# A change to a kernel

A Trainium2 kernel in raw Bass. Each change is traced through the code before it is run; then its result is given, and at the end why.

## The inputs

From the reference program:

~~~python
D_MODEL = 1024
BATCH = 1
SEQ = 1024
DEPTH = 2
N_EVEN = (DEPTH + 1) // 2
N_ODD = DEPTH // 2
LRU_WIDTH = 512
LRU_BLOCKS = 8
LRU_BLOCK = LRU_WIDTH // LRU_BLOCKS
LRU_CONV = 4
LRU_C = 8.0
MLA_HEADS = 8
Q_LORA = 256
KV_LORA = 128
QK_NOPE = 64
QK_ROPE = 32
V_HEAD = 64
ROPE_THETA = 10000.0
Q_BLOCK = 128
EVEN_IN = 2 * LRU_WIDTH + Q_LORA + KV_LORA + QK_ROPE
EVEN_MIX = LRU_WIDTH + MLA_HEADS * V_HEAD
M_HEADS = 4
M_QK = 128
M_V = 256
M_CHUNK = 64
GATE_CAP = 15.0
ODD_IN = 2 * M_HEADS * M_QK + 2 * M_HEADS * M_V + 2 * M_HEADS
ODD_MIX = M_HEADS * M_V
D_FF = 2816
FFN_CONV = 3
EPS = 1e-6
kernel_name = "hybrid_rglru_mla_mlstm_convffn"
~~~

The reference program's inputs, by name, type and shape:

~~~text
x: float32 [1, 1024, 1024]
positions: int32 [1, 1024]
e_norm_g: float32 [1, 1024]
e_w_in: float32 [1, 1024, 1440]
e_lru_conv_w: float32 [1, 4, 512]
e_lru_conv_b: float32 [1, 512]
e_lru_w_a: float32 [1, 8, 64, 64]
e_lru_b_a: float32 [1, 8, 64]
e_lru_w_x: float32 [1, 8, 64, 64]
e_lru_b_x: float32 [1, 8, 64]
e_lru_lambda: float32 [1, 512]
e_q_norm_g: float32 [1, 256]
e_w_qb: float32 [1, 256, 768]
e_kv_norm_g: float32 [1, 128]
e_w_kvb: float32 [1, 128, 1024]
e_w_out: float32 [1, 1024, 1024]
o_norm_g: float32 [1, 1024]
o_w_in: float32 [1, 1024, 3080]
o_b_igate: float32 [1, 4]
o_b_fgate: float32 [1, 4]
o_out_norm_g: float32 [1, 1024]
o_w_out: float32 [1, 1024, 1024]
f_norm_g: float32 [2, 1024]
f_w_up: float32 [2, 1024, 5632]
f_conv_w: float32 [2, 3, 5632]
f_conv_b: float32 [2, 5632]
f_w_down: float32 [2, 2816, 1024]
final_norm_g: float32 [1024]
~~~

## The kernel

This version passes the check below. Parts that the changes do not touch are left out, as marked.

~~~python
from contextlib import ExitStack
import numpy as np
import concourse.bass as bass
from concourse import mybir
ALU = mybir.AluOpType
ACT = mybir.ActivationFunctionType
F32 = mybir.dt.float32
F32R = mybir.dt.float32r
I32 = mybir.dt.int32
AX_X = mybir.AxisListType.X
P = 128
D = 1024
S = 1024
HALF = 512
KT = D // P
TT = S // P
EPS = 1e-6
LRU_W = 512
LRU_T = LRU_W // P
Q_LORA = 256
KV_LORA = 128
HEADS = 8
NOPE, ROPE, VH = 64, 32, 64
QK = NOPE + ROPE
QK_SCALE = float(QK) ** -0.5
MH, MQK, MV = 4, 128, 256
MVA = MV + 2
GATE_CAP = 15.0
D_FF = 2816
FT = D_FF // P
FG = FT // 2
RING = 4
STAGE = 2
# ... lines 34 to 40 left out
TILES = T_FFN1 + 3 * FT
# ... lines 42 to 48 left out
NPAR = _n
C_ID, C_ONE, C_TRI, C_MASKQ, C_MASKS, C_ROPE = 0, P, 2 * P, 3 * P, 4 * P, 5 * P
NCON = 5 * P + 8
TWO_PI = 2.0 * np.pi
# ... lines 53 to 55 left out
MAGIC = 12582912.0
SIN_MAX = 3.1415925
BIG = 1e30
class Chain:
    def __init__(self, eng, sem):
        self.eng, self.sem, self.n, self.shift = eng, sem, 0, 0
    def link(self, ins):
        ins.then_inc(self.sem, 1)
        self.n += 1
        self.eng.wait_ge(self.sem, self.shift + self.n)
    def add(self, ins):
        ins.then_inc(self.sem, 1)
        self.n += 1
        return self.n
    def wait(self, n):
        self.eng.wait_ge(self.sem, self.shift + n)
    def enter(self, i, per):
        self.shift, self.start, self.per = i * per, self.n, per
    def leave(self, count):
        assert self.n - self.start == self.per, (self.n - self.start, self.per)
        self.n += self.per * (count - 1)
        self.shift = 0
def build(nc, wt, xt, pos, par, con, wqb, wkvb, wlru, wg, spill, out, upto=4):
    with ExitStack() as ctx:
        def psum(name, shape):
            return ctx.enter_context(nc.psum_tensor(name, shape, F32))
        sems = {}
        def sem(name):
            if name not in sems:
                sems[name] = ctx.enter_context(nc.semaphore(name))
            return sems[name]
        base = -(-nc.sbuf_base // 32) * 32
        room = (nc.sbuf_usable_end - base) // 32 * 32 - 32
        ctx.enter_context(nc.sbuf_tensor("arena", [P, room // 4], F32))
        KB = 1024
        def at(name, off, shape, dt=F32):
            size = int(np.prod(shape[1:])) * 4
            assert off + size <= room, (name, off, size, room)
            return nc.alloc_sbuf_tensor_at(name, shape, dt, offset=base + off)
# ... lines 95 to 100 left out
        cons = at("cons", c0, [P, NCON])
# ... lines 102 to 127 left out
        qh = at("qh", sh + 16 * KB, [P, 2, S])
        kh = at("kh", sh + 24 * KB, [P, 2, S])
        rt1 = at("rt1", sh + 32 * KB, [P, S])
        rt2 = at("rt2", sh + 36 * KB + 32, [P, S])
        x0 = sh + 41 * KB
        lat = at("lat", x0, [P, 3, S])
        posi = at("posi", x0, [P, S], I32)
        kpe = at("kpe", x0 + 12 * KB, [P, S])
        tab = at("tab", x0 + 16 * KB, [P, S])
# ... lines 137 to 139 left out
        wkvb_s = at("wkvb_s", x0 + 28 * KB, [P, 1024])
        wh = at("wh", x0 + 32 * KB, [P, 2, 3 * P])
        hid_hi = at("hid_hi", sh + 32 * KB, [P, 2, S], F32R)
        hid_lo = at("hid_lo", sh + 40 * KB, [P, 2, S], F32R)
# ... lines 144 to 150 left out
        kT = at("kT", q1 + 16 * KB, [P, MH, S])
        sigo = at("sigo", q1, [P, 2, HALF])
        m1 = q1 + 32 * KB
        cst = at("cst", m1, [P, MH, MVA])
# ... lines 155 to 177 left out
        assert nw + 15 * KB + 512 + MH * MV * 4 <= sh
        ident = cons[:, C_ID:C_ID + P]
        ones = cons[:, C_ONE:C_ONE + P]
        tri = cons[:, C_TRI:C_TRI + P]
        maskq = cons[:, C_MASKQ:C_MASKQ + P]
        masks = cons[:, C_MASKS:C_MASKS + P]
        std, rstd = small[:, 0:8], small[:, 8:16]
        eps = small[:, 16:17]
        lcoef, lexp = small[:, 20:24], small[:, 80:84]
        l0, l1, l2, l3 = small[:, 24:28], small[:, 28:32], small[:, 32:36], small[:, 36:40]
        nmax, rsum, rinv = small[:, 40:42], small[:, 84:88], small[:, 44:46]
        mss, mden, mrd, mt2, msd, mrs, msc = (small[:, 48 + 4 * n:52 + 4 * n] for n in range(7))
        one_col = ones[:, 0:1]
        order = [6, 7, 0, 1, 4, 5, 2, 3]
        turns = [(4, 6, 2), (5, 0, 2), (7, 2, 4)]
        groups_before = [sum(1 if q < 4 else 2 for q in order[:k]) for k in range(TT)]
        group_parity = [g % 2 for g in groups_before]
        def groups_of(qt):
            return [(a, min(4, qt + 1 - a)) for a in range(0, qt + 1, 4)]
        def pcol(name, i, n=1):
            return pars[:, _cols[name] + i:_cols[name] + i + n]
        ps = psum("ps", [P, 8, HALF])
        all_tokens = [slice(s * HALF, (s + 1) * HALF) for s in range(2)]
        w_landed = [sem(f"w_landed{n}") for n in range(STAGE)]
        w_hi, w_ready, w_used = sem("w_hi"), sem("w_ready"), sem("w_used")
        x_in = [sem(f"x_in{k}") for k in range(KT)]
        x_second = [sem(f"x_second{k}") for k in range(KT)]
        half_done = sem("half_done")
        block = ctx.enter_context(nc.Block())
        @block.sync
        def _(sp):
            sp.dma_start(cons[:], con).then_inc(sem("const_in"), 16)
            sp.dma_start(pars[:], par).then_inc(sem("const_in"), 16)
            def load(t, n, round_):
                if n is not None:
                    sp.wait_ge(w_ready, n)
                sp.dma_start(stage[:, round_, :], wt[bass.ds(t * P, P), :]).then_inc(w_landed[round_], 16)
# ... lines 215 to 232 left out
        def _(pool):
            def split(r, landed, hi_count, used):
                slot, st = r % RING, r % STAGE
                pool.wait_ge(w_landed[st], landed)
                if used is not None:
                    pool.wait_ge(w_used, used)
                nc.gpsimd.tensor_tensor(whi[:, slot, :], stage[:, st, :], one_col.to_broadcast([P, 1024]),
                                        ALU.mult).then_inc(w_hi, 1)
                pool.wait_ge(w_hi, hi_count)
                nc.gpsimd.tensor_tensor(wlo[:, slot, :], stage[:, st, :], whi[:, slot, :].bitcast(F32),
                                        ALU.subtract).then_inc(w_ready, 1)
# ... lines 244 to 251 left out
            def rc(n):
                return cons[rows, C_ROPE + n:C_ROPE + n + 1]
# ... lines 254 to 260 left out
            ch.link(nc.gpsimd.tensor_scalar(ang, ang, rc(2), SIN_MAX, ALU.add, ALU.min))
            nc.gpsimd.tensor_scalar(ang, ang, -SIN_MAX, None, ALU.max).then_inc(sem("angles"), 1)
            pool.wait_ge(sem("angles"), 1)
            with pool.Fori(1, TILES // RING) as i:
                for r in range(RING):
# ... lines 266 to 272 left out
        def units(name):
            tiles = small_norms.get(name, KT)
            if name in tile_by_tile:
                return [(k, s) for k in range(tiles) for s in range(2)]
            return [(k, s) for s in range(2) for k in range(tiles)]
        def nbase(name, kind):
            before = norms[:norms.index(name)]
            wide = [n for n in before if n not in small_norms]
            return {"sq": sum(len(units(n)) for n in before), "acc": 2 * (KT - 2) * len(wide),
                    "half": 2 * len(before), "piece": 2 * KT * len(wide)}[kind]
        def sq_count(name, k, s):
            return nbase(name, "sq") + units(name).index((k, s)) + 1
        def acc_count(name, k, s):
            return nbase(name, "acc") + [u for u in units(name) if 1 <= u[0] <= KT - 2].index((k, s)) + 1
        def pe_sums(pe, name, s, squares):
            bank = norm_banks[name][s]
            def add(src, first, last):
                for c in range(4):
                    mm = nc.tensor.matmul(ps[:, bank, c:c + 1], src[:, (4 * s + c) * P:(4 * s + c + 1) * P], one_col,
                                          start=first and c == 0, stop=last, skip_group_check=True)
                return mm
# ... lines 294 to 303 left out
        def pe_spread(pe, name, s, dg):
            pe.wait_ge(sem("norm_diag"), nbase(name, "half") + s + 1)
            nc.tensor.matmul(ps[:, norm_banks[name][s], :], ones, dg[:, all_tokens[s]],
                             start=True, stop=True).then_inc(sem("norm_bc"), 1)
        def act_square(act, name, k, s, src, squares):
            scale = float(small_norms.get(name, KT)) ** -0.5 * float(P) ** -0.5
            if k >= 2:
                act.wait_ge(sem("norm_acc"), acc_count(name, max(1, k - 2), s))
            nc.scalar.activation(squares[:, k % 2, all_tokens[s]], src[:, all_tokens[s]], ACT.Square,
                                 scale=scale).then_inc(sem("norm_sq"), 1)
        def act_std(act, name, s):
            act.wait_ge(sem("norm_mean"), nbase(name, "half") + s + 1)
            nc.scalar.activation(std[:, 4 * s:4 * s + 4], ps[:, norm_banks[name][s], 0:4], ACT.Sqrt,
                                 bias=eps).then_inc(sem("norm_std"), 1)
        def act_squares(act, name, ready, std_at=None):
            for n, (k, s) in enumerate(units(name)):
                ready(k, s)
                act_square(act, name, k, s, hT[:, k, :], sq)
                if n == std_at:
                    act_std(act, name, 0)
        def act_round(act, name, std_0=False):
            if std_0:
                act_std(act, name, 0)
            for n in range(2 * KT):
                if n == 1:
                    act_std(act, name, 1)
                act.wait_ge(sem("norm_xn"), nbase(name, "piece") + n + 1)
                nc.scalar.copy(ahi[:, n % KT, all_tokens[n // KT]], xnf[:, n % 2, 0:HALF]
                               ).then_inc(sem("norm_hi"), 1)
        def dve_accumulate(dve, name, k, s):
            dve.wait_ge(sem("norm_sq"), sq_count(name, k, s))
            if k >= 2:
                dve.wait_ge(sem("norm_acc"), acc_count(name, k - 1, s))
            nc.vector.tensor_tensor(acc[:, all_tokens[s]], (sq[:, 0, :] if k == 1 else acc)[:, all_tokens[s]],
                                    sq[:, k % 2, all_tokens[s]], ALU.add).then_inc(sem("norm_acc"), 1)
        def dve_diagonal(dve, ch, name, s, dg):
            dve.wait_ge(sem("norm_std"), nbase(name, "half") + s + 1)
            ch.link(nc.vector.reciprocal(rstd[:, 4 * s:4 * s + 4], std[:, 4 * s:4 * s + 4]))
            nc.vector.tensor_tensor(dg[:, all_tokens[s]].rearrange("p (c t) -> p c t", c=4),
                                    ident.unsqueeze(1).to_broadcast([P, 4, P]),
                                    rstd[:, 4 * s:4 * s + 4].unsqueeze(2).to_broadcast([P, 4, P]),
                                    ALU.mult).then_inc(sem("norm_diag"), 1)
        def dve_norm(dve, ch, name, gain):
            work = [(n % KT, all_tokens[n // KT]) for n in range(2 * KT)]
            def lo(n):
                k, tok = work[n]
                dve.wait_ge(sem("norm_hi"), nbase(name, "piece") + n + 1)
                nc.vector.tensor_tensor(alo[:, k, tok], xnf[:, n % 2, 0:HALF], ahi[:, k, tok].bitcast(F32),
                                        ALU.subtract).then_inc(sem("norm_ready"), 1)
# ... lines 353 to 364 left out
            lo(len(work) - 1)
        def spread_banks(bank):
            return ps[:, bank:bank + 2, :].rearrange("p a b -> p (a b)")
        def product3(bank, wcols, slot, rhs_k, k_first, k_last, tok):
            hi, lo = whi[:, slot, wcols], wlo[:, slot, wcols]
            nc.tensor.matmul(bank, hi, rhs_k[0][:, tok], start=k_first, stop=False)
            nc.tensor.matmul(bank, hi, rhs_k[1][:, tok], start=False, stop=False)
            return nc.tensor.matmul(bank, lo, rhs_k[0][:, tok], start=False, stop=k_last)
        def m_tile(pe, t, slot, banks, evac=None, xn=None):
            pe.wait_ge(w_ready, t + 1)
            for s in range(2):
                if evac is not None:
                    evac(s)
                for k in range(KT):
                    if xn is not None:
                        xn(k, s)
                    mm = product3(ps[:, banks[s], :], slice(k * P, (k + 1) * P), slot,
                                  (ahi[:, k, :], alo[:, k, :]), k == 0, k == KT - 1,
                                  slice(s * HALF, (s + 1) * HALF))
                mm.then_inc(half_done if s == 0 else w_used, 1)
        def normed_tiles(pe, t, name, count=2):
            pe.wait_ge(w_ready, t + count)
            for s in range(2):
                for k in range(KT):
                    if s == 0 and k == 4:
                        pe_spread(pe, name, 1, diag)
                    pe.wait_ge(sem("norm_ready"), nbase(name, "piece") + s * KT + k + 1)
                    for n in range(count):
                        mm = product3(ps[:, 2 * n + s, :], slice(k * P, (k + 1) * P), (t + n) % RING,
                                      (ahi[:, k, :], alo[:, k, :]), k == 0, k == KT - 1, all_tokens[s])
                        if k == KT - 1:
                            mm.then_inc(half_done if s == 0 else w_used, 1)
        def pe_mlp(pe, L, t0, next_norm):
            up_read, added = sem(L + "up_read"), sem(L + "added")
            def up(t, slot, n, gv):
                m_tile(pe, t, slot, (2 * gv, 2 * gv + 1),
                       lambda s: pe.wait_ge(up_read, n * 4 + 2 * gv + s - 3))
# ... lines 402 to 421 left out
            def pair(t, tm, g, last=False):
                for gv in range(2):
                    up(t + gv, (tm + gv) % RING, g * 2 + 1, gv)
                if not last:
                    for gv in range(2):
                        up(t + 2 + gv, (tm + 2 + gv) % RING, g * 2 + 2, gv)
                d = 2 if last else 4
                down(t + d, ((tm + d) % RING, (tm + d + 1) % RING), g, last)
# ... lines 430 to 436 left out
        def half_base(t):
            n = t
            for a, b in ((T_L1_V, T_L1_V + 8),):
                n -= max(0, min(t, b) - a)
            for f in (T_FFN0, T_FFN1):
                if t >= f + 3 * FT:
                    n -= FT
            return n
        def act_mlp(act, ch, L, t0):
            hb = half_base(t0)
            def evac(n, t, gv, first=False):
                buf = upg if gv == 0 else upv
                if not first:
                    act.wait_ge(sem(L + "conv"), n * 2 + gv - 1)
                for s in range(2):
                    if s == 0:
                        act.wait_ge(half_done, n * 2 + (hb + gv + 1))
                    else:
                        act.wait_ge(w_used, t + gv + 1)
                    nc.scalar.copy(buf[:, 2 + s * HALF:2 + (s + 1) * HALF],
                                   ps[:, 2 * gv + s, :]).then_inc(sem(L + "up_read"), 1)
            def finish(n, j, down=None):
                act.wait_ge(sem(L + "conv"), n * 2 + 2)
                nc.scalar.activation(cvg[:, :], cvg[:, :], ACT.Silu).then_inc(sem(L + "silu"), 1)
                act.wait_ge(sem(L + "prod"), n + 1)
                if down is not None:
                    act.wait_ge(w_used, down)
                nc.scalar.copy(hid_hi[:, j, :], cvv[:, :]).then_inc(sem(L + "hid_hi"), 1)
            def pair(t, g, last=False):
                for gv in range(2):
# ... lines 467 to 491 left out
                def w(i):
                    return pars[:, bass.ds(n * 8 + (col + gv * 4 + i), 1)]
# ... lines 494 to 503 left out
            def conv(n, gv):
                for i in range(3):
                    conv_step(n, gv, i)
            def prod(n):
                dve.wait_ge(sem(L + "silu"), n + 1)
                nc.vector.tensor_tensor(cvv[:, :], cvg[:, :], cvv[:, :], ALU.mult).then_inc(sem(L + "prod"), 1)
            def lo(n, j):
                dve.wait_ge(sem(L + "hid_hi"), n + 1)
                nc.vector.tensor_tensor(hid_lo[:, j, :], cvv[:, :], hid_hi[:, j, :].bitcast(F32),
                                        ALU.subtract).then_inc(sem(L + "hid"), 1)
                dve.wait_ge(sem(L + "hid"), n + 1)
# ... lines 515 to 573 left out
        def m_tiles(pe, t0, count, read, ready):
            with pe.Fori(0, count // 4) as i:
                for b in range(4):
                    m_tile(pe, i * 4 + (t0 + b), (t0 + b) % RING, (2 * (b % 2), 2 * (b % 2) + 1),
                           lambda s: pe.wait_ge(read, i * 8 + (2 * b + s + 1)),
                           ready if b == 0 else None)
# ... lines 580 to 594 left out
        def _(pe):
# ... lines 596 to 603 left out
            with pe.Fori(0, LRU_T // 2) as i:
                for jj in range(2):
# ... lines 606 to 614 left out
                    for g in range(2):
                        for s in range(2):
                            nc.tensor.matmul(ps[:, 4 + 2 * g + s, :], wlfix[:, jj, g * P:(g + 1) * P],
                                             xc[:, s * HALF:(s + 1) * HALF], start=True, stop=True
                                             ).then_inc(sem("lru_pre"), 1)
            t = 2 * LRU_T
# ... lines 621 to 632 left out
            for s in range(2):
                pe_sums(pe, "nq", s, sqb)
            for s in range(2):
                pe_spread(pe, "nq", s, diagb)
            pe.wait_ge(sem("wb_in"), 32)
            pe.wait_ge(sem("kv_normed"), 1)
            wv = wkvb_s[:, :].rearrange("p (h e) -> p h e", h=HEADS)[:, :, NOPE:NOPE + VH]
            for c in range(TT):
                if c >= 2:
                    pe.wait_ge(sem("v_read"), c - 1)
                nc.tensor.matmul(ps[:, 2 + c % 2, :], lat[:, 2, c * P:(c + 1) * P], wv,
                                 start=True, stop=True).then_inc(sem("v_mm"), 1)
            def project(h, par, part):
                if part == 0:
                    pe.wait_ge(sem("wh_in"), h * 3 + 3)
                pe.wait_ge(sem("proj_read"), h * 4 + part)
                s = part % 2
                tok = slice(s * HALF, (s + 1) * HALF)
                if part < 2:
                    for k in range(2):
                        mm = nc.tensor.matmul(ps[:, 0, :], wh[:, par, k * P:(k + 1) * P], lat[:, k, tok],
                                              start=(k == 0), stop=(k == 1))
                else:
                    mm = nc.tensor.matmul(ps[0:NOPE, 0, :], wh[:, par, 2 * P:2 * P + NOPE], lat[:, 2, tok],
                                          start=True, stop=True)
                mm.then_inc(sem("proj"), 1)
            def scores(h, par, k, step):
                qt = order[k]
                if k == 0:
                    pe.wait_ge(sem("proj_read"), h * 4 + 4)
                if not isinstance(step, int) or step >= 2:
                    pe.wait_ge(sem("probs"), (step - 1) + 1)
                b = 1 + 2 * (k % 2)
                n = (qt + 1) * P
                for a in range(0, n, HALF):
                    w = min(HALF, n - a)
                    mm = nc.tensor.matmul(ps[:, b + a // HALF, 0:w], qh[0:QK, par, qt * P:(qt + 1) * P],
                                          kh[0:QK, par, a:a + w], start=True, stop=True)
                mm.then_inc(sem("scores"), 1)
            def transpose(k, step, grp):
                pe.wait_ge(sem("probs"), step + 1 + 1)
                for n, (a, w) in enumerate(groups_of(order[k])):
                    pe.wait_ge(sem("pt_read"), grp + n + 1)
                    for kb in range(a, a + w):
                        mm = nc.tensor.transpose(ps[:, 5 + (group_parity[k] + n) % 2, (kb - a) * P:(kb - a + 1) * P],
                                                 pbuf[:, k % 2, kb * P:(kb + 1) * P], ident)
                    mm.then_inc(sem("pt"), 1)
            def weigh(h, k, step, grp):
                pe.wait_ge(sem("o_read"), step + 1)
                qt = order[k]
                o = ps[:, 7, 0:VH]
                for n, (a, w) in enumerate(groups_of(qt)):
                    pe.wait_ge(sem("pt_read"), (grp + (n + 2)) + 1)
                    for kb in range(a, a + w):
                        mm = nc.tensor.matmul(o, ptb[:, k % 2, kb * P:(kb + 1) * P],
                                              vtok[:, kb, bass.ds(h * VH, VH)], start=(kb == 0), stop=(kb == qt),
                                              skip_group_check=True)
                mm.then_inc(sem("o"), 1)
            def turn(p, n, last):
                _, first, blocks = turns[n]
                done = max(order.index(b) for b in range(first, first + blocks))
                pe.wait_ge(sem("o_read"), (p * 16 + (8 + done + 1)) + 1)
                if n == 0:
                    pe.wait_ge(sem("proj_read"), p * 8 + (8 if last else 12))
                else:
                    pe.wait_ge(sem("y_read"), p * 3 + n + 1)
                for b in range(blocks):
                    mm = nc.tensor.transpose(ps[:, 0, b * P:(b + 1) * P], opair[:, first + b, :], ident)
                mm.then_inc(sem("yt"), 1)
            def head_pair(p, last=False):
                for i in range(16):
                    par, k = i // 8, i % 8
                    step = p * 16 + i
                    grp = p * 24 + (12 * par + groups_before[k])
                    transpose(k, step, grp)
                    j = i + 2
                    if not (last and j >= 16):
                        scores(p * 2 + j // 8, (j // 8) % 2, j % 8, p * 16 + j)
                    if i == 0:
                        pe.wait_ge(sem("y_read"), p * 3 + 1)
                    if k < 4 and not (last and par == 1):
                        project(p * 2 + par + 1, 1 - par, k)
                    weigh(p * 2 + par, k, step, grp)
                    for n, (slot, _, _) in enumerate(turns):
                        if par == 1 and slot == k:
                            turn(p, n, last)
            pe.wait_ge(sem("v_read"), TT)
            pe.wait_ge(sem("q_normed"), 2)
            pe.wait_ge(sem("kpe_ready"), 1)
            for part in range(4):
                project(0, 0, part)
            for i in range(2):
                scores(0, 0, i, i)
            with pe.Fori(0, HEADS // 2 - 1) as p:
                head_pair(p)
            head_pair(HEADS // 2 - 1, last=True)
            pe.wait_ge(sem("lru_split"), LRU_T)
            pe.wait_ge(sem("y_read"), len(turns) * (HEADS // 2) + 1)
            m_tiles(pe, T_L0_OUT, KT, sem("L0res"), None)
            for s in range(2):
                pe_sums(pe, "F0n", s, sq)
            pe_spread(pe, "F0n", 0, diag)
            pe_mlp(pe, "F0", T_FFN0, "n1")
            def gate_product():
                pe.wait_ge(sem("wg_split"), 1)
                for s in range(2):
                    for k in range(KT):
                        wk, tok = slice(k * P, (k + 1) * P), slice(s * HALF, (s + 1) * HALF)
                        nc.tensor.matmul(ps[:, 4 + s, :], wghi[:, wk], ahi[:, k, tok], start=(k == 0), stop=False)
                        nc.tensor.matmul(ps[:, 4 + s, :], wghi[:, wk], alo[:, k, tok], start=False, stop=False)
                        mm = nc.tensor.matmul(ps[:, 4 + s, :], wglo[:, wk], ahi[:, k, tok], start=False,
                                              stop=(k == KT - 1))
                    mm.then_inc(sem("g_mm"), 1)
            def gates_turn():
                pe.wait_ge(sem("g_in"), 1)
                for c in range(TT):
                    mm = nc.tensor.transpose(ps[:, 6, c * 8:(c + 1) * 8], grow[:, c * P:(c + 1) * P], ident[0:8, 0:8])
                mm.then_inc(sem("g_pre"), 1)
            def gates_sum():
                pe.wait_ge(sem("g_sp"), 1)
                nc.tensor.matmul(ps[:, 5, 0:TT * MH], tri, gsp, start=True, stop=True
                                 ).then_inc(sem("g_cum"), 1)
            def gates_rows():
                pe.wait_ge(sem("g_a"), 2)
                nc.tensor.transpose(ps[0:32, 6, 0:P], ga, ident)
                nc.tensor.transpose(ps[0:32, 6, P:2 * P], gnb, ident).then_inc(sem("g_turned"), 1)
            def gates_ends():
                pe.wait_ge(sem("g_max"), 2)
                nc.tensor.matmul(ps[0:1, 7, 0:32], gAT[0:32, P - 1:P], ident[0:32, 0:32], start=True, stop=True)
                nc.tensor.matmul(ps[0:1, 7, 32:64], g_last, ident[0:32, 0:32], start=True, stop=True
                                 ).then_inc(sem("g_rows"), 1)
            def gates_spread():
                pe.wait_ge(sem("g_m"), 1)
                nc.tensor.matmul(ps[0:32, 7, 64:65], m_row, ones[0:1, 0:1], start=True, stop=True)
                nc.tensor.matmul(ps[:, 7, 128:160], ones[0:1, :], m_row, start=True, stop=True)
                nc.tensor.matmul(ps[:, 7, 160:192], ones[0:1, :], ml_row, start=True, stop=True
                                 ).then_inc(sem("g_spread"), 1)
            def gates_stabilisers():
                pe.wait_ge(sem("g_MT"), 1)
                nc.tensor.transpose(ps[:, 7, 256:288], gMT[0:32, :], ident[0:32, 0:32]).then_inc(sem("g_M"), 1)
# ... lines 773 to 846 left out
            def chunk_turn(c):
                for b in range(2):
                    n = 2 * c + b
                    pe.wait_ge(sem("m_hn"), c + 1)
                    if n >= 1:
                        pe.wait_ge(sem("m_y"), 4 * n)
                    for i in range(4):
                        h, e = 2 * b + i // 2, i % 2
                        mm = nc.tensor.transpose(ps[:, 7, i * P:(i + 1) * P], mhn[:, h, e * P:(e + 1) * P], ident)
                    mm.then_inc(sem("m_turned"), 1)
# ... lines 857 to 875 left out
        def _(act):
# ... lines 877 to 880 left out
            act.dma_start(wlru_s[:], wlru).then_inc(sem("wlru_in"), 16)
            act.dma_start(wkvb_s[:], wkvb).then_inc(sem("wb_in"), 16)
            act.wait_ge(sem("const_in"), 32)
            act.wait_ge(sem("eps_set"), 1)
            act.wait_ge(sem("lam_abs"), 1)
            nc.scalar.activation(l1, l0, ACT.Exp).then_inc(sem("lam_exp"), 1)
            act_squares(act, "n0", lambda k, s: act.wait_ge((x_in, x_second)[s][k], 16), KT + 1)
            act_round(act, "n0")
            def lru_par(j, n):
                return pars[:, bass.ds(j * 8 + (_cols["lru"] + n), 1)]
            act.wait_ge(sem("wlru_in"), 16)
            act.wait_ge(sem("lcoef"), 1)
            act.wait_ge(sem("angles"), 1)
            nc.scalar.activation(tab[64:128, :], lat[64:128, 1, :], ACT.Sin,
                                 scale=cons[64:128, C_ROPE + 3:C_ROPE + 4]).then_inc(sem("tab_ready"), 1)
            with act.Fori(0, LRU_T // 2) as i:
                for jj in range(2):
                    j = i * 2 + jj
                    t = i * 4 + 2 * jj
                    act.wait_ge(sem("lru_pre"), j * 4 + 1)
                    nc.scalar.copy(wlfix[:, jj, :], wlru_s[:, bass.ds(j, 1), :].rearrange("p a b -> p (a b)")
                                   ).then_inc(sem("wlfix_in"), 1)
                    act.wait_ge(sem("xc_ready"), j + 1)
                    act.wait_ge(half_done, t + 1)
                    nc.scalar.copy(xrp[:, 3:3 + HALF], ps[:, 0, :]).then_inc(sem("xr_read"), 1)
                    act.wait_ge(w_used, t + 1)
                    nc.scalar.copy(xrp[:, 3 + HALF:3 + S], ps[:, 1, :]).then_inc(sem("xr_read"), 1)
                    act.wait_ge(sem("ylru"), j + 1)
                    act.wait_ge(w_used, t + 2)
# ... lines 910 to 915 left out
                                         bias=lru_par(j, 6)).then_inc(sem("lru_i"), 1)
                    act.wait_ge(sem("lru_r"), j + 1 + 1)
                    nc.scalar.activation(lc[:, :], lr[:, :], ACT.Exp,
                                         scale=small[:, bass.ds(j + 80, 1)]).then_inc(sem("lru_a"), 1)
                    act.wait_ge(sem("lru_a"), j + 1)
                    nc.scalar.activation(lr[:, :], lr[:, :], ACT.Tanh,
                                         scale=small[:, bass.ds(j + 20, 1)]).then_inc(sem("lru_u"), 1)
                    act.wait_ge(sem("lru_u"), j + 1)
                    nc.scalar.activation(ls[:, :], lr[:, :], ACT.Sqrt).then_inc(sem("lru_sq"), 1)
            t = 2 * LRU_T
            act.wait_ge(sem("lru_pre"), 4 * LRU_T + 1)
            act.dma_start(wqb_s[:], wqb).then_inc(sem("wb_in"), 16)
            act.wait_ge(sem("tab_ready"), 1)
            def latent(n, t, banks):
                act.wait_ge(w_used, t + 1)
                nc.scalar.copy(lat[:, n, :], spread_banks(banks)).then_inc(sem("lat_in"), 1)
            latent(2, t, 0)
            act.wait_ge(sem("lat_in"), 1)
            for s in range(2):
                act_square(act, "nk", 0, s, lat[:, 2, :], sqb)
            latent(0, t + 1, 2)
            for s in range(2):
                act_std(act, "nk", s)
            latent(1, t + 2, 4)
            for k in range(2):
                act.wait_ge(sem("lat_in"), k + 2)
                for s in range(2):
                    act_square(act, "nq", k, s, lat[:, k, :], sqb)
            for s in range(2):
                act_std(act, "nq", s)
            act.wait_ge(w_used, T_L0_OUT)
            for j in range(LRU_T):
                act.wait_ge(sem("ylru"), j + 1 + 1)
                nc.scalar.copy(ahi[:, j, :], ylru[:, j, :]).then_inc(sem("lru_hi"), 1)
            for c in range(TT):
                act.wait_ge(sem("v_mm"), c + 1)
                nc.scalar.copy(vtok[:, c, :], ps[:, 2 + c % 2, :]).then_inc(sem("v_read"), 1)
            act.wait_ge(sem("wb_in"), 32)
            def head_weights(h, par):
                if not isinstance(h, int) or h >= 2:
                    act.wait_ge(sem("proj"), h * 4 - 4)
                for n in range(2):
                    nc.scalar.copy(wh[:, par, n * P:(n + 1) * P],
                                   wqb_s[:, n, bass.ds(h * P, P)]).then_inc(sem("wh_in"), 1)
                nc.scalar.copy(wh[:, par, 2 * P:3 * P], wkvb_s[:, bass.ds(h * P, P)]).then_inc(sem("wh_in"), 1)
            def nope(h, par, part):
                s = part % 2
                tok = slice(s * HALF, (s + 1) * HALF)
                act.wait_ge(sem("proj"), h * 4 + (part + 1))
                if part < 2:
                    nc.scalar.mul(qh[0:NOPE, par, tok], ps[0:NOPE, 0, :], QK_SCALE).then_inc(sem("q_nope"), 1)
                else:
                    nc.scalar.copy(kh[0:NOPE, par, tok], ps[0:NOPE, 0, :]).then_inc(sem("proj_read"), 1)
            def exps(k, step):
                n = (order[k] + 1) * P
                act.wait_ge(sem("nmax"), step + 1)
                b = 1 + 2 * (k % 2)
                sc = ps[:, b:b + 2, :].rearrange("p a b -> p (a b)")[:, 0:n]
                nc.scalar.activation(pbuf[:, k % 2, 0:n], sc, ACT.Exp, bias=nmax[:, k % 2:k % 2 + 1],
                                     accum_out=rsum[:, k % 4:k % 4 + 1]).then_inc(sem("probs"), 1)
            def turned(k, step, grp):
                act.wait_ge(sem("o"), step + 1)
                for n, (a, w) in enumerate(groups_of(order[k])):
                    act.wait_ge(sem("pt"), grp + (n + 1))
                    nc.scalar.copy(ptb[:, k % 2, a * P:(a + w) * P],
                                   ps[:, 5 + (group_parity[k] + n) % 2, 0:w * P]).then_inc(sem("pt_read"), 1)
            def y_hi(p, n):
                _, first, blocks = turns[n]
                act.wait_ge(sem("yt"), (p * 3 + (n + 1)) + 1)
                nc.scalar.copy(ahi[:, bass.ds(p + LRU_T, 1), first * P:(first + blocks) * P].rearrange("p a b -> p (a b)"),
                               ps[:, 0, 0:blocks * P]).then_inc(sem("y_hi"), 1)
            def head_pair(p, last=False):
                for i in range(16):
                    par, k = i // 8, i % 8
                    if not (last and i == 15):
                        exps((i + 1) % 8, p * 16 + (i + 1))
                    turned(k, p * 16 + i, p * 24 + (12 * par + groups_before[k]))
                    for n, (slot, _, _) in enumerate(turns):
                        if par == 1 and k == min(slot + 1, 7):
                            y_hi(p, n)
                    if k < 4 and not (last and par == 1):
                        nope(p * 2 + par + 1, 1 - par, k)
                    if k == 4 and not last:
                        head_weights(p * 2 + par + 2, par)
            act.wait_ge(sem("kpe_in"), 2)
            act.wait_ge(sem("ylru"), LRU_T + 1)
            head_weights(0, 0)
            head_weights(1, 1)
            for part in range(4):
                nope(0, 0, part)
            exps(0, 0)
            with act.Fori(0, HEADS // 2 - 1) as p:
                head_pair(p)
            head_pair(HEADS // 2 - 1, last=True)
            act.wait_ge(sem("o"), 8 * HEADS + 2)
            for k in range(KT):
                act.dma_start(hT[:, k, :], xt[k * P:(k + 1) * P, :]).then_inc(x_in[k], 16)
            act_squares(act, "F0n", lambda k, s: act.wait_ge(sem("L0res"), 2 * k + s + 5))
            act_round(act, "F0n", std_0=True)
            act_mlp(act, ch, "F0", T_FFN0)
            last_added = 2 * KT * (FG - 1) + 4
            act_squares(act, "n1", lambda k, s: act.wait_ge(sem("F0added"), last_added + KT * s + k + 1), KT + 5)
# ... lines 1018 to 1020 left out
            act.wait_ge(sem("wg_in"), 16)
            nc.scalar.copy(wghi[:], wgs[:]).then_inc(sem("wg_hi"), 1)
            hb = half_base(T_L1)
            def head_part(h, qk):
                for s in range(2):
                    if s == 0:
                        act.wait_ge(half_done, hb + 2 * h + qk + 1)
                    else:
                        act.wait_ge(w_used, T_L1 + 2 * h + qk + 1)
                    tok = slice(s * HALF, (s + 1) * HALF)
                    if qk == 0:
                        ins = nc.scalar.mul(qT[:, h, tok], ps[:, s, :], float(MQK) ** -0.5)
                    else:
                        ins = nc.scalar.copy(kT[:, h, tok], ps[:, 2 + s, :])
                    ins.then_inc(sem("l1_read"), 1)
            head_part(0, 0)
            head_part(0, 1)
            act.wait_ge(sem("g_mm"), 2)
            nc.scalar.copy(grow, spread_banks(4)[0:8, :]).then_inc(sem("g_in"), 1)
            head_part(1, 0)
            tv = gt.rearrange("p (c g) -> p c g", c=TT)
            act.wait_ge(sem("g_z"), 1)
            nc.scalar.activation(gt, gz, ACT.Tanh, scale=1.0 / GATE_CAP).then_inc(sem("g_tanh"), 1)
            act.wait_ge(sem("g_tanh"), 1)
            ch.link(nc.scalar.activation(gex.rearrange("p (c g) -> p c g", c=TT), tv[:, :, MH:2 * MH], ACT.Exp,
                                         scale=-GATE_CAP))
            nc.scalar.activation(gsp, gex, ACT.Ln, bias=one_col).then_inc(sem("g_sp"), 1)
            head_part(1, 1)
# ... lines 1049 to 1062 left out
            def stab(c):
                act.wait_ge(sem("m_bc"), c + 1)
                if c >= 2:
                    act.wait_ge(sem("msw"), c - 1)
                for h in range(MH):
                    nc.scalar.activation(mw[:, c % 2, h * P:(h + 1) * P], ps[:, 0, h * P:(h + 1) * P], ACT.Exp,
                                         bias=ga[:, 4 * c + h:4 * c + h + 1], scale=-1.0).then_inc(sem("mw"), 1)
            def squares(c, h):
                act.wait_ge(sem("m_num_read"), 4 * c + h + 1)
                if c + h >= 1:
                    act.wait_ge(sem("m_sq"), 4 * c + h)
                nc.scalar.activation(junk[:], mnum[:, h, 0:MV], ACT.Square,
                                     accum_out=mss[:, h:h + 1]).then_inc(sem("m_sq"), 1)
            act.wait_ge(sem("g_e"), 1)
            stab(0)
            for c in range(TT):
# ... lines 1079 to 1090 left out
                act.wait_ge(sem("m_v"), c + 1)
                nc.scalar.activation(msd, mt2, ACT.Sqrt, bias=eps, scale=1.0 / MV).then_inc(sem("m_sd"), 1)
            hb = half_base(T_L1_O)
            for m in range(KT):
# ... lines 1095 to 1118 left out
        def _(dve):
            ch = Chain(dve, sem("dve_chain"))
# ... lines 1121 to 1155 left out
                    def w(n):
                        return pars[:, bass.ds(j * 8 + (_cols["lru"] + n), 1)]
# ... lines 1158 to 1180 left out
            dve.wait_ge(sem("norm_bc"), nbase("nk", "half") + 2)
            nc.vector.scalar_tensor_tensor(out=lat[:, 2, :], in0=lat[:, 2, :], scalar=pcol("kv_g", 0),
                                           in1=spread_banks(0), op0=ALU.mult, op1=ALU.mult
                                           ).then_inc(sem("kv_normed"), 1)
            dve.wait_ge(w_used, T_L0_OUT)
            dve.wait_ge(sem("tab_ready"), 1)
            a32, b32 = slice(NOPE, QK), slice(QK, P)
            kr = spread_banks(6)
            nc.vector.tensor_tensor(rt1[a32, :], kr[a32, :], tab[a32, :], ALU.mult)
            ch.link(nc.vector.tensor_tensor(rt2[a32, :], kr[b32, :], tab[b32, :], ALU.mult))
            nc.vector.tensor_tensor(kpe[a32, :], rt1[a32, :], rt2[a32, :], ALU.add).then_inc(sem("kpe_ready"), 1)
            for s in range(2):
                dve_diagonal(dve, ch, "nq", s, diagb)
            dve.wait_ge(sem("norm_bc"), nbase("nq", "half") + 2)
            for k in range(2):
                nc.vector.scalar_tensor_tensor(out=lat[:, k, :], in0=lat[:, k, :], scalar=pcol("q_g", k),
                                               in1=spread_banks(4), op0=ALU.mult, op1=ALU.mult
                                               ).then_inc(sem("q_normed"), 1)
            for j in range(LRU_T):
                dve.wait_ge(sem("lru_hi"), j + 1)
                nc.vector.tensor_tensor(alo[:, j, :], ylru[:, j, :], ahi[:, j, :].bitcast(F32),
                                        ALU.subtract).then_inc(sem("lru_split"), 1)
            dve.wait_ge(sem("kpe_ready"), 1)
            dve.wait_ge(sem("lru_split"), LRU_T)
            for par in range(2):
                nc.vector.tensor_copy(kh[a32, par, :], kpe[a32, :]).then_inc(sem("kpe_in"), 1)
            def rotate(h, par, part, per_chain):
                tok = slice(part * HALF, (part + 1) * HALF)
                dve.wait_ge(sem("q_nope"), h * 2 + (part + 1))
                nc.vector.scalar_tensor_tensor(out=rt1[a32, 0:HALF], in0=ps[a32, 0, :], scalar=QK_SCALE,
                                               in1=tab[a32, tok], op0=ALU.mult, op1=ALU.mult)
                ch.link(nc.vector.scalar_tensor_tensor(out=rt2[a32, 0:HALF], in0=ps[b32, 0, :], scalar=QK_SCALE,
                                                       in1=tab[b32, tok], op0=ALU.mult, op1=ALU.mult))
                nc.vector.tensor_tensor(qh[a32, par, tok], rt1[a32, 0:HALF], rt2[a32, 0:HALF], ALU.add
                                        ).then_inc(sem("proj_read"), 1)
            def maxima(k, step):
                n = (order[k] + 1) * P
                b = 1 + 2 * (k % 2)
                sc = ps[:, b:b + 2, :].rearrange("p a b -> p (a b)")
                dve.wait_ge(sem("scores"), step + 1)
                if not isinstance(step, int) or step >= 1:
                    dve.wait_ge(sem("probs"), (step - 1) + 1)
                ch.link(nc.vector.tensor_tensor(sc[:, n - P:n], sc[:, n - P:n], maskq, ALU.add))
                nc.vector.tensor_reduce(nmax[:, k % 2:k % 2 + 1], sc[:, 0:n], AX_X, ALU.max,
                                        negate=True).then_inc(sem("nmax"), 1)
            def outputs(p, par, k, step):
                dve.wait_ge(sem("probs"), step + 1 + 1)
                ch.link(nc.vector.reciprocal(rinv[:, k % 2:k % 2 + 1], rsum[:, k % 4:k % 4 + 1]))
                dve.wait_ge(sem("o"), step + 3)
                if par == 0:
                    dve.wait_ge(sem("yt"), p * 3 + 1)
                nc.vector.tensor_scalar(opair[:, order[k], par * VH:(par + 1) * VH],
                                        ps[:, 7, 0:VH],
                                        rinv[:, k % 2:k % 2 + 1], None, ALU.mult).then_inc(sem("o_read"), 1)
            def y_lo(p, n):
                _, first, blocks = turns[n]
                tok = slice(first * P, (first + blocks) * P)
                dve.wait_ge(sem("y_hi"), p * 3 + (n + 1))
                hi = ahi[:, bass.ds(p + LRU_T, 1), tok].rearrange("p a b -> p (a b)")
                lo = alo[:, bass.ds(p + LRU_T, 1), tok].rearrange("p a b -> p (a b)")
                nc.vector.tensor_tensor(lo, ps[:, 0, 0:blocks * P], hi.bitcast(F32), ALU.subtract
                                        ).then_inc(sem("y_read"), 1)
            def head_pair(p, last=False):
                for i in range(16):
                    par, k = i // 8, i % 8
                    if not (last and i >= 14):
                        maxima((i + 2) % 8, p * 16 + (i + 2))
                    if k < 2 and not (last and par == 1):
                        rotate(p * 2 + par + 1, 1 - par, k, None)
                    outputs(p, par, k, p * 16 + i)
                    for n, (slot, _, _) in enumerate(turns):
                        if par == 1 and k == min(slot + 1, 7):
                            y_lo(p, n)
            for part in range(2):
                rotate(0, 0, part, None)
            for i in range(2):
                maxima(i, i)
            with dve.Fori(0, HEADS // 2 - 1) as p:
                ch.enter(p, 36)
                head_pair(p)
            ch.leave(HEADS // 2 - 1)
            head_pair(HEADS // 2 - 1, last=True)
            dve_out(dve, ch, "L0", T_L0_OUT, 32, "F0n")
            dve_norm(dve, ch, "F0n", "f_g0")
            dve_mlp(dve, ch, "F0", T_FFN0, 0, "n1")
            dve.sem_inc(sem("sigo"), 4)
            dve.sem_inc(sem("L1res"), 4)
# ... lines 1268 to 1306 left out
            def stab_rows(c):
                if c == 0:
                    dve.wait_ge(sem("g_MT"), 1)
                else:
                    dve.wait_ge(sem("m_bc"), c)
                for h in range(MH):
                    ins = nc.vector.tensor_scalar(mtx[0:32, h * P:(h + 1) * P], gMT[0:32, :],
                                                  ident[0:32, 4 * c + h:4 * c + h + 1], None, ALU.mult)
                ins.then_inc(sem("mtx"), 1)
            def weights(c):
                dve.wait_ge(sem("mw"), 4 * c + 4)
                dve.wait_ge(sem("m_qk"), c + 1)
                if c >= 2:
                    dve.wait_ge(sem("m_kv"), 4 * c - 4)
                nc.vector.tensor_tensor(msw[:, c % 2, :], ps[:, 1, :], mw[:, c % 2, :], ALU.mult
                                        ).then_inc(sem("msw"), 1)
                dve.wait_ge(sem("m_kt"), c + 1)
                for h in range(MH):
                    n = 4 * c + h
                    nc.vector.tensor_scalar(mkw[:, c % 2, h * P:(h + 1) * P], ps[:, 2, h * P:(h + 1) * P],
                                            g_exp[:, 64 + n:65 + n], None, ALU.mult).then_inc(sem("mkw"), 1)
            def gather(c):
                for b in range(2):
                    dve.wait_ge(sem("m_turned"), 2 * c + b + 1)
                    for i in range(4):
                        h, e = 2 * b + i // 2, i % 2
                        nc.vector.tensor_scalar(vaug[:, c, h, e * P:(e + 1) * P], ps[:, 7, i * P:(i + 1) * P],
                                                pcol("out_g", 2 * h + e), None, ALU.mult).then_inc(sem("m_y"), 1)
# ... lines 1335 to 1399 left out
def _m_tile(w, cols):
    k = w.shape[0] // P
    return w[:, cols].reshape(k, P, P).transpose(1, 0, 2).reshape(P, k * P)
def _mlp_tiles(up, down):
    def ups(f):
        return [_m_tile(up, slice(f * P, (f + 1) * P)), _m_tile(up, slice(D_FF + f * P, D_FF + (f + 1) * P))]
    tiles = ups(0)
    for g in range(FG):
        tiles += ups(2 * g + 1)
        if g < FG - 1:
            tiles += ups(2 * g + 2)
        tiles += [down[(2 * g + j) * P:(2 * g + j + 1) * P, :] for j in range(2)]
    return tiles
def kernel(**inputs):
# ... lines 1414 to 1456 left out
    def columns(v):
        return v.reshape(-1, P).T
    par = np.zeros((P, NPAR), np.float32)
    def put(name, v):
        par[:, _cols[name]:_cols[name] + v.shape[1]] = v
# ... lines 1462 to 1472 left out
    put("gate_b", np.broadcast_to(np.tile(np.concatenate([a["o_b_igate"][0], a["o_b_fgate"][0]]), TT), (P, 8 * TT)))
# ... lines 1474 to 1485 left out
    con[NOPE:, C_ROPE] = np.tile(freq, 4)
# ... lines 1487 to 1495 left out
    aps = {n: nc.dram_tensor("in_" + n, v.shape, mybir.dt.from_np(v.dtype), kind="ExternalInput").ap()
           for n, v in arrays.items()}
    spill = nc.dram_tensor("spill", (P, KT * S), F32, kind="Internal").ap()
    out = nc.dram_tensor("out_0", (D, S), F32, kind="ExternalOutput").ap()
# ... lines 1500 to 1503 left out
~~~

## The check

Each version is built for the chip and then run in the instruction-level simulator with its race detector on. The run must end, and the outputs must be finite and agree with the reference within bounds. A version can fail by a data race, a semaphore race, a deadlock, NaN or inf, wrong values, a read of memory that it has not written, or a refusal by the build. The simulator fills memory that was never written with NaN and refuses most reads of bytes that still belong to an earlier tile.

## Change 1, to the kernel above

~~~diff
--- before.py
+++ after.py
@@ -192,6 +192,7 @@
         turns = [(4, 6, 2), (5, 0, 2), (7, 2, 4)]
         groups_before = [sum(1 if q < 4 else 2 for q in order[:k]) for k in range(TT)]
         group_parity = [g % 2 for g in groups_before]
+        first_banks = (0, 5, 6, 7)
         def groups_of(qt):
             return [(a, min(4, qt + 1 - a)) for a in range(0, qt + 1, 4)]
         def pcol(name, i, n=1):
@@ -642,18 +643,19 @@
                     pe.wait_ge(sem("v_read"), c - 1)
                 nc.tensor.matmul(ps[:, 2 + c % 2, :], lat[:, 2, c * P:(c + 1) * P], wv,
                                  start=True, stop=True).then_inc(sem("v_mm"), 1)
-            def project(h, par, part):
+            def project(h, par, part, bank=0):
                 if part == 0:
                     pe.wait_ge(sem("wh_in"), h * 3 + 3)
-                pe.wait_ge(sem("proj_read"), h * 4 + part)
+                if bank == 0 and not (isinstance(h, int) and h == 0):
+                    pe.wait_ge(sem("proj_read"), h * 4 + part)
                 s = part % 2
                 tok = slice(s * HALF, (s + 1) * HALF)
                 if part < 2:
                     for k in range(2):
-                        mm = nc.tensor.matmul(ps[:, 0, :], wh[:, par, k * P:(k + 1) * P], lat[:, k, tok],
+                        mm = nc.tensor.matmul(ps[:, bank, :], wh[:, par, k * P:(k + 1) * P], lat[:, k, tok],
                                               start=(k == 0), stop=(k == 1))
                 else:
-                    mm = nc.tensor.matmul(ps[0:NOPE, 0, :], wh[:, par, 2 * P:2 * P + NOPE], lat[:, 2, tok],
+                    mm = nc.tensor.matmul(ps[0:NOPE, bank, :], wh[:, par, 2 * P:2 * P + NOPE], lat[:, 2, tok],
                                           start=True, stop=True)
                 mm.then_inc(sem("proj"), 1)
             def scores(h, par, k, step):
@@ -720,7 +722,7 @@
             pe.wait_ge(sem("q_normed"), 2)
             pe.wait_ge(sem("kpe_ready"), 1)
             for part in range(4):
-                project(0, 0, part)
+                project(0, 0, part, first_banks[part])
             for i in range(2):
                 scores(0, 0, i, i)
             with pe.Fori(0, HEADS // 2 - 1) as p:
@@ -890,9 +892,6 @@
                 return pars[:, bass.ds(j * 8 + (_cols["lru"] + n), 1)]
             act.wait_ge(sem("wlru_in"), 16)
             act.wait_ge(sem("lcoef"), 1)
-            act.wait_ge(sem("angles"), 1)
-            nc.scalar.activation(tab[64:128, :], lat[64:128, 1, :], ACT.Sin,
-                                 scale=cons[64:128, C_ROPE + 3:C_ROPE + 4]).then_inc(sem("tab_ready"), 1)
             with act.Fori(0, LRU_T // 2) as i:
                 for jj in range(2):
                     j = i * 2 + jj
@@ -925,6 +924,9 @@
             t = 2 * LRU_T
             act.wait_ge(sem("lru_pre"), 4 * LRU_T + 1)
             act.dma_start(wqb_s[:], wqb).then_inc(sem("wb_in"), 16)
+            act.wait_ge(sem("angles"), 1)
+            nc.scalar.activation(tab[64:128, :], lat[64:128, 1, :], ACT.Sin,
+                                 scale=cons[64:128, C_ROPE + 3:C_ROPE + 4]).then_inc(sem("tab_ready"), 1)
             act.wait_ge(sem("tab_ready"), 1)
             def latent(n, t, banks):
                 act.wait_ge(w_used, t + 1)
@@ -958,14 +960,14 @@
                     nc.scalar.copy(wh[:, par, n * P:(n + 1) * P],
                                    wqb_s[:, n, bass.ds(h * P, P)]).then_inc(sem("wh_in"), 1)
                 nc.scalar.copy(wh[:, par, 2 * P:3 * P], wkvb_s[:, bass.ds(h * P, P)]).then_inc(sem("wh_in"), 1)
-            def nope(h, par, part):
+            def nope(h, par, part, bank=0):
                 s = part % 2
                 tok = slice(s * HALF, (s + 1) * HALF)
                 act.wait_ge(sem("proj"), h * 4 + (part + 1))
                 if part < 2:
-                    nc.scalar.mul(qh[0:NOPE, par, tok], ps[0:NOPE, 0, :], QK_SCALE).then_inc(sem("q_nope"), 1)
+                    nc.scalar.mul(qh[0:NOPE, par, tok], ps[0:NOPE, bank, :], QK_SCALE).then_inc(sem("q_nope"), 1)
                 else:
-                    nc.scalar.copy(kh[0:NOPE, par, tok], ps[0:NOPE, 0, :]).then_inc(sem("proj_read"), 1)
+                    nc.scalar.copy(kh[0:NOPE, par, tok], ps[0:NOPE, bank, :]).then_inc(sem("proj_read"), 1)
             def exps(k, step):
                 n = (order[k] + 1) * P
                 act.wait_ge(sem("nmax"), step + 1)
@@ -1002,7 +1004,7 @@
             head_weights(0, 0)
             head_weights(1, 1)
             for part in range(4):
-                nope(0, 0, part)
+                nope(0, 0, part, first_banks[part])
             exps(0, 0)
             with act.Fori(0, HEADS // 2 - 1) as p:
                 head_pair(p)
@@ -1204,12 +1206,12 @@
             dve.wait_ge(sem("lru_split"), LRU_T)
             for par in range(2):
                 nc.vector.tensor_copy(kh[a32, par, :], kpe[a32, :]).then_inc(sem("kpe_in"), 1)
-            def rotate(h, par, part, per_chain):
+            def rotate(h, par, part, bank=0):
                 tok = slice(part * HALF, (part + 1) * HALF)
                 dve.wait_ge(sem("q_nope"), h * 2 + (part + 1))
-                nc.vector.scalar_tensor_tensor(out=rt1[a32, 0:HALF], in0=ps[a32, 0, :], scalar=QK_SCALE,
+                nc.vector.scalar_tensor_tensor(out=rt1[a32, 0:HALF], in0=ps[a32, bank, :], scalar=QK_SCALE,
                                                in1=tab[a32, tok], op0=ALU.mult, op1=ALU.mult)
-                ch.link(nc.vector.scalar_tensor_tensor(out=rt2[a32, 0:HALF], in0=ps[b32, 0, :], scalar=QK_SCALE,
+                ch.link(nc.vector.scalar_tensor_tensor(out=rt2[a32, 0:HALF], in0=ps[b32, bank, :], scalar=QK_SCALE,
                                                        in1=tab[b32, tok], op0=ALU.mult, op1=ALU.mult))
                 nc.vector.tensor_tensor(qh[a32, par, tok], rt1[a32, 0:HALF], rt2[a32, 0:HALF], ALU.add
                                         ).then_inc(sem("proj_read"), 1)
@@ -1246,13 +1248,13 @@
                     if not (last and i >= 14):
                         maxima((i + 2) % 8, p * 16 + (i + 2))
                     if k < 2 and not (last and par == 1):
-                        rotate(p * 2 + par + 1, 1 - par, k, None)
+                        rotate(p * 2 + par + 1, 1 - par, k)
                     outputs(p, par, k, p * 16 + i)
                     for n, (slot, _, _) in enumerate(turns):
                         if par == 1 and k == min(slot + 1, 7):
                             y_lo(p, n)
             for part in range(2):
-                rotate(0, 0, part, None)
+                rotate(0, 0, part, first_banks[part])
             for i in range(2):
                 maxima(i, i)
             with dve.Fori(0, HEADS // 2 - 1) as p:
~~~

### Trace

1. Hunks in order.
- `first_banks = (0, 5, 6, 7)` is a new Python tuple.
- `project` gains `bank`. Its `proj_read` wait is skipped when `bank != 0` or `h` is the int 0, and its outputs go to `ps[:, bank, :]`.
- The opening four calls use banks 0, 5, 6, 7.
- ACT: the Sin that reads `lat[64:128, 1, :]`, writes `tab[64:128, :]` and increments `tab_ready`, with its `angles` wait, moves from before the LRU loop to after the `wqb_s` DMA.
- `nope` gains `bank`; its opening calls use `first_banks`.
- `rotate` trades `per_chain` for `bank` and reads `ps[a32, bank, :]` and `ps[b32, bank, :]`. Its opening calls use banks 0 and 5; loop calls keep bank 0.

2. Are banks 0, 5, 6, 7 free when the opening projections write them?
- Bank 0 last held the kv spread, read through `spread_banks(0)`, and PE waits `kv_normed >= 1`.
- Bank 5 held the nq spread. Both DVE reads of `spread_banks(4)` end by `q_normed` = 2, and PE waits `sem("q_normed"), 2`.
- Banks 6 and 7 held `kr = spread_banks(6)`. The add behind both reads increments `kpe_ready`, which PE waits at 1.
- The v products use banks 2 and 3, drained by `v_read >= TT`.
The four writes are ordered behind the earlier readers.

3. Do later writers wait for the new readers?
- `scores(0, 0, 0, 0)` waits `proj_read >= 4`, which needs two DVE adds and two ACT copies. ACT's `mul` of parts 0 and 1 precedes the DVE read through `q_nope`.
- The first transposes into banks 5 and 6, the first `weigh` into bank 7 and `project(1, 1, 0)` into bank 0 all come after that on PE.
No later write overtakes a reader.

4. Do ACT and DVE collide on one bank? ACT reads bank 0 (part 0), 5 (part 1), 6, 7. DVE reads bank 0 after `q_nope >= 1` and bank 5 after `q_nope >= 2`. ACT may read 5, 6 or 7 while DVE reads 0, and 6 or 7 while DVE reads 5. PE writes a bank before `proj` lets ACT in. No bank is shared at one time.

5. Is `proj_read` ambiguous now? DVE and ACT increments for head 0 can interleave, for instance ACT's part 2 before DVE's part 1. The waits at 1, 2 and 3 for head 0 are gone. The first remaining wait asks for 4, the total of all four. `project(1, 1, 0)` also asks for 4; part 1 asks for 5, and by then only DVE's part 0 can add. The loop's `h` is `p*2+par+1`, never 0, and the last trip's ints (7) keep the wait. Counts agree.

6. Weights: `wh_in >= 3` is kept at part 0, covering the three copies of head 0. `head_weights(2, 0)` waits `proj >= 4`, so slot 0 is not overwritten early.

7. What else did the removed `proj_read` waits order? In the old chain, `project(0, 0, 1)` waited `proj_read >= 1`, which is the increment on rotate part 0's add into `qh`. Then `proj` = 2, `q_nope` = 2, and DVE's rotate part 1 started. So DVE's second rotate ran after completion of its own first add. DVE now does:
- part 0: write `rt1[a32, 0:HALF]`; write `rt2[a32, 0:HALF]` with `ch.link`; add reading both, incrementing `proj_read`.
- part 1: wait `q_nope >= 2`; write `rt1[a32, 0:HALF]`; write `rt2[a32, 0:HALF]`.
`q_nope` = 2 comes from ACT after `proj` = 2, and PE's part 1 now waits for nothing from DVE. ACT's part 1 waits only for `proj`. The last link covers the `rt2` write, not the add that follows it.

8. Does another wait close this? Between the add and the next `rt1` write there is only `dve.wait_ge(sem("q_nope"), h * 2 + (part + 1))`. No own-engine wait on `proj_read` is there. In the loop, rotate k=0 is followed by `outputs` and `maxima`, whose links come after the add, and `project` part 1 still waits `h*4+1`; trips 0, 1 and the last are covered. Only the opening pair is bare, and both scratch rows are affected.

9. Does the same engine's order suffice? The Trainium skill's Vector page says queues are FIFO, but that its DRAIN is not a data-visibility fence, and it measures stale same-engine read-after-write. For a write after a read it does not say plainly. The kernel itself waits on that hazard repeatedly: ACT's Exp reads `lr`, then `act.wait_ge(sem("lru_a"), j + 1)` comes before Tanh overwrites `lr`. ACT waits `tab_ready` before `latent(...)` rewrites what Sin read. DVE waits `hid` directly after `lo` reads `cvv`. These fit a checker that requires a completion wait for a same-engine overwrite. The add and the next `rt1` write are then two unordered accesses to the same bytes.

10. The moved Sin. `tab_ready >= 1` still follows it, so `latent(1, t + 1 + 1, 4)` cannot overwrite `lat[:, 1]` first. DVE waits `tab_ready` before reading `tab`. The angles must survive the LRU loop in `lat[64:128, 1, :]`, at x0+4 KB to x0+8 KB. The placements of the LRU buffers and of `wqb_s` are left out, as are any hidden `tab_ready` waits, so this stays open. `angles` comes from pool before its tile loop, so no cycle shows in the printed lines.

11. Operands: `ps[0:NOPE, 6, :]` and `ps[0:NOPE, 7, :]` are one 2 KiB bank each. `rotate` keeps one PSUM input and one SBUF input. Legal.

12. Weighing. PSUM use, semaphore totals and weights close. The fault found is rotate part 1 overwriting `rt1` and `rt2` without an ordering after part 0's add, met in the attention prologue. It holds structurally on every schedule if same-engine overwrites need a wait; FIFO order on DVE is the one argument for passing. The aliasing of `lat` during the LRU loop is a lesser, unseen risk. The forecast is a data race report on the rotation scratch.

Verdict before the run: it fails with a data race (chance of passing: 30 in 100).

### Result

The version failed with a data race.

~~~text
RaceCondition: Single-core race (core 0)
WRITE(rt1_78) without proper synchronization with prior op READ(rt1_78) which is DVE instruction #134, but this WRITE is only synchronized with DVE instructions through #133.
Prior Instruction I-8109 : DVE TensorTensor wait:S[dve_chain]>=60 out=[dt.float32@qh_76_set+131072:[[2048, 32], [1, 512]]] in=[dt.float32@rt1_78_set+65536:[[1024, 32], [1, 512]], dt.float32@rt2_79_set+65536:[[1024, 32], [1, 512]]] op=AluOpType.add  update:S[proj_read]++1
Current Instruction I-8111 : DVE TensorScalarPtr wait:S[q_nope]>=2 out=[dt.float32@rt1_78_set+65536:[[1024, 32], [1, 512]]] in=[dt.float32@ps_set+264704:[[4096, 32], [1, 512]], 0.10206207261596575, dt.float32@tab_83_set+66048:[[1024, 32], [1, 512]]] op0=AluOpType.mult reverse0=False op1=AluOpType.mult reverse1=False apply_transpose=False is_tensor_scalar_addr=False is_scalar_tensor_tensor=True is_tensor_tensor_scan=False negate_second_output=False 
~~~

## Trying a fix

Steps 7 and 8 found this fault: DVE #134 is part 0's add reading `rt1`, while I-8111 is part 1's multiply overwriting it after `q_nope` >= 2 and is synchronized only through #133, the `rt2` write linked at `dve_chain` 60. Disjoint `tok` columns remove the overlap in both scratch rows.

~~~diff
--- before.py
+++ after.py
@@ -1210,9 +1210,9 @@
                 tok = slice(part * HALF, (part + 1) * HALF)
                 dve.wait_ge(sem("q_nope"), h * 2 + (part + 1))
-                nc.vector.scalar_tensor_tensor(out=rt1[a32, 0:HALF], in0=ps[a32, bank, :], scalar=QK_SCALE,
+                nc.vector.scalar_tensor_tensor(out=rt1[a32, tok], in0=ps[a32, bank, :], scalar=QK_SCALE,
                                                in1=tab[a32, tok], op0=ALU.mult, op1=ALU.mult)
-                ch.link(nc.vector.scalar_tensor_tensor(out=rt2[a32, 0:HALF], in0=ps[b32, bank, :], scalar=QK_SCALE,
+                ch.link(nc.vector.scalar_tensor_tensor(out=rt2[a32, tok], in0=ps[b32, bank, :], scalar=QK_SCALE,
                                                        in1=tab[b32, tok], op0=ALU.mult, op1=ALU.mult))
-                nc.vector.tensor_tensor(qh[a32, par, tok], rt1[a32, 0:HALF], rt2[a32, 0:HALF], ALU.add
+                nc.vector.tensor_tensor(qh[a32, par, tok], rt1[a32, tok], rt2[a32, tok], ALU.add
                                         ).then_inc(sem("proj_read"), 1)
             def maxima(k, step):
~~~

Part 1 now writes columns 512 to 1023 while part 0's add reads 0 to 511. Both rows are already `[P, S]`, and `kpe_ready` orders their earlier full-width use. The links in `maxima` precede any reuse by the next head. Semaphore totals and the 36 links per trip stay the same. The risks are a left-out buffer sharing the upper columns during attention and a later fault hidden by this one; both look small. Chance of passing: 87 in 100.

The patched version passed the check.

The run confirms that with part 0 in columns 0 to 511 and part 1 in columns 512 to 1023 the check finds no race on either scratch row, and that no hidden fault followed (not run on a chip). The patch cures the fault: the shared bytes are gone. It adds no wait and keeps the whole change. It gives up only the reuse of the lower columns; the upper ones were already allocated. No other printed place needs mending.

## Why change 1 failed

The rule comes from the message: between two DVE instructions such as these, an overwrite must be synchronized with the completion of the earlier read, and a link on the instruction before that read does not cover it.

Before the change, part 1's projection waited for `proj_read` at 1, which only part 0's add could supply, and `proj` and `q_nope` carried that completion back to DVE.

Whether a chip would be harmed is unclear (not run): the stale results that the Vector page measures on one engine are reads after writes, while the race here is a write after a read.

The trace in hindsight. The forecast was right. Steps 7 and 8 decided it. Step 5 holds: the wait at 4 needs all four head 0 increments, and after `project(1, 1, 0)` only DVE's part 0 of head 1 can supply the fifth. Step 9 names the wrong page for the FIFO queues: the skill's PSUM and TensorE pages state it, while the Vector page gives the DRAIN warning and the stale read-after-write measurement. Step 12's doubt that DVE's FIFO order might let it pass is settled by the message. The doubt over the angles in `lat[64:128, 1, :]` (step 10, left-out placements) is settled for the simulator: the patched version keeps the moved Sin and passed. That `rt2` is hit too is likely, since part 0's add reads both rows and part 1 writes both again with no wait on that add.

To carry over. When a change drops a wait, here because the results are spread over more PSUM banks than the one it guarded, list everything that wait ordered indirectly, including reuse of SBUF scratch such as `rt1` by the engine that supplied the increment.
